# A change to a kernel

A Trainium2 kernel in raw Bass. Each change is traced through the code before it is run; then its result is given, and at the end why.

## The inputs

From the reference program:

~~~python
D_MODEL = 2048
BATCH = 1
SEQ = 256
DEPTH = 2
HEAD_DIM = 128
SB_HEADS = 6
RET_HEADS = 4
DSA_HEADS = 6
D_SB = SB_HEADS * HEAD_DIM
D_RET = RET_HEADS * HEAD_DIM
D_DSA = DSA_HEADS * HEAD_DIM
D_MIX = D_SB + D_RET + D_DSA
KV_RANK = 256
IDX_HEADS = 8
IDX_DIM = 64
IDX_SCALE = IDX_DIM ** -0.5 * IDX_HEADS ** -0.5
TOPK_MAX = 256
Q_BLOCK = 128
RET_CHUNK = 128
N_EXPERTS = 16
N_GROUPS = 4
EXPERTS_PER_GROUP = N_EXPERTS // N_GROUPS
TOP_K_EXPERTS = 2
D_FF_EXPERT = 512
LN_EPS = 1e-5
RMS_EPS = 1e-6
GN_EPS = 1e-6
DEEPNORM_ALPHA = (2 * DEPTH) ** 0.25
DEEPNORM_BETA = (8 * DEPTH) ** -0.25
SPLITS = (D_SB, D_SB, D_SB,
          D_RET, D_RET, D_RET, D_RET,
          D_DSA, KV_RANK, IDX_HEADS * IDX_DIM, IDX_DIM, IDX_HEADS)
D_IN = sum(SPLITS)
kernel_name = 'hybrid_sb_ret_dsa_grouped_moe_deepnorm'
_drawn_inputs = setup_inputs
def setup_inputs(seed: int = 0) -> dict:
    key = jax.random.key(seed)
    ks = jax.random.split(key, 16)
    f32 = jnp.float32
    nrm = lambda k, shp, sc: jax.random.normal(k, shp, f32) * sc
    return {
        'x': nrm(ks[0], (BATCH, SEQ, D_MODEL), 1.0),
        'w_in': nrm(ks[1], (DEPTH, D_MODEL, D_IN), D_MODEL ** -0.5),
        'w_kv_up': nrm(ks[2], (DEPTH, KV_RANK, DSA_HEADS * 2 * HEAD_DIM), KV_RANK ** -0.5),
        'kv_norm_g': 1.0 + nrm(ks[3], (DEPTH, KV_RANK), 0.02),
        'ret_gn_g': 1.0 + nrm(ks[4], (DEPTH, D_RET), 0.02),
        'w_o': nrm(ks[5], (DEPTH, D_MIX, D_MODEL), D_MIX ** -0.5 * DEEPNORM_BETA),
        'ln1_g': 1.0 + nrm(ks[6], (DEPTH, D_MODEL), 0.02),
        'ln1_b': nrm(ks[7], (DEPTH, D_MODEL), 0.02),
        'w_router': nrm(ks[8], (D_MODEL, N_EXPERTS), D_MODEL ** -0.5),
        'w_gate': nrm(ks[9], (DEPTH, N_EXPERTS, D_MODEL, D_FF_EXPERT), D_MODEL ** -0.5),
        'w_up': nrm(ks[10], (DEPTH, N_EXPERTS, D_MODEL, D_FF_EXPERT), D_MODEL ** -0.5),
        'w_down': nrm(ks[11], (DEPTH, N_EXPERTS, D_FF_EXPERT, D_MODEL), D_FF_EXPERT ** -0.5 * DEEPNORM_BETA),
        'ln2_g': 1.0 + nrm(ks[12], (DEPTH, D_MODEL), 0.02),
        'ln2_b': nrm(ks[13], (DEPTH, D_MODEL), 0.02),
    }
def setup_inputs(seed=0):
    import zlib
    import numpy as np
    out = dict(_drawn_inputs(seed))
    spreads = {}
    factors = {'kv_norm_g': 3.618}
    for name, (base, spread) in spreads.items():
        noise = np.random.default_rng([zlib.crc32(name.encode()), seed]).standard_normal(out[name].shape)
        drawn = base * np.exp(spread * noise) if base else spread * noise
        out[name] = __import__('jax').numpy.asarray(drawn.astype(out[name].dtype))
    for name, factor in factors.items():
        out[name] = (out[name] * factor).astype(out[name].dtype)
    return out
~~~

## The kernel

This version passes the check below. Parts that the changes do not touch are left out, as marked.

~~~python
from contextlib import ExitStack
import concourse.bass as bass
from concourse import mybir
F32 = mybir.dt.float32
I32 = mybir.dt.int32
U32 = mybir.dt.uint32
ALU = mybir.AluOpType
ACT = mybir.ActivationFunctionType
AX_X = mybir.AxisListType.X
P = 128
D_MODEL, SEQ, DEPTH = 2048, 256, 2
TILES = SEQ // P
HEAD_DIM = 128
SB_HEADS, RET_HEADS, DSA_HEADS = 6, 4, 6
KV_RANK, IDX_HEADS, IDX_DIM = 256, 8, 64
TOPK = min(256, SEQ // 4)
N_EXPERTS, N_GROUPS, D_FF = 16, 4, 512
PER_GROUP = N_EXPERTS // N_GROUPS
LN_EPS, RMS_EPS, GN_EPS = 1e-5, 1e-6, 1e-6
ALPHA = (2 * DEPTH) ** 0.25
SCALE = HEAD_DIM ** -0.5
IDX_SCALE = IDX_DIM ** -0.5 * IDX_HEADS ** -0.5
NEG = -1.0e30
TAKEN = -3.0e38
C_SBQ = 0
C_SBK = C_SBQ + SB_HEADS * HEAD_DIM
C_SBV = C_SBK + SB_HEADS * HEAD_DIM
C_RQ = C_SBV + SB_HEADS * HEAD_DIM
C_RK = C_RQ + RET_HEADS * HEAD_DIM
C_RV = C_RK + RET_HEADS * HEAD_DIM
C_RG = C_RV + RET_HEADS * HEAD_DIM
C_DQ = C_RG + RET_HEADS * HEAD_DIM
C_CKV = C_DQ + DSA_HEADS * HEAD_DIM
C_QI = C_CKV + KV_RANK
C_KI = C_QI + IDX_HEADS * IDX_DIM
C_W = C_KI + IDX_DIM
D_IN = C_W + IDX_HEADS
KT = D_MODEL // P
NW = 512
KU = 4
CHUNK_UNITS = KT // KU
RING = 8
CHUNKS = [10, 11, 9, 8, 0, 1, 2, 5, 6, 4, 7, 3]
WO_CHUNKS = D_MODEL // NW
IN_UNITS = len(CHUNKS) * CHUNK_UNITS
WO_UNITS = WO_CHUNKS * CHUNK_UNITS
EXPERT_UNITS = 3 * CHUNK_UNITS
MOE = IN_UNITS + WO_UNITS
SLOTS = P
ROWS = 2 * SEQ
COUNTS = 4 * N_EXPERTS + 2
OVER_W, OVER_X, OVER_PE, OVER_ACT, OVER_DVE, OVER_LINK = 16 * EXPERT_UNITS, 32, 10, 6, 5, 3
RT_END = 5 * D_MODEL + 8 * TILES * N_EXPERTS
PAIRS = N_EXPERTS // 2 - 1
PAIR_UNITS = 2 * EXPERT_UNITS
LAYER_UNITS = IN_UNITS + WO_UNITS + N_EXPERTS * EXPERT_UNITS
LAYER_TURNS = LAYER_UNITS // RING
FRONT_0 = MOE
FRONT_ODD = FRONT_0 + 2 * CHUNK_UNITS
BACK_EVEN = FRONT_ODD + 2 * CHUNK_UNITS
FRONT_EVEN = BACK_EVEN + CHUNK_UNITS
BACK_ODD = FRONT_EVEN + 2 * CHUNK_UNITS
LAST = PAIRS * PAIR_UNITS
BACK_LAST = BACK_EVEN + LAST + CHUNK_UNITS
TRI = 3 * P
MOST_OVERS = DEPTH * (ROWS // (SLOTS + 1))
T_ID = 0
T_SUM = T_ID + P
T_NONE = T_SUM + P
T_STRICT = T_NONE + P
T_NSTRICT = T_STRICT + P
T_CAUSAL = T_NSTRICT + P
T_DECAY = T_CAUSAL + P
T_COS = T_DECAY + RET_HEADS * TRI
T_SIN = T_COS + TILES * HEAD_DIM
T_RANK = T_SIN + TILES * HEAD_DIM
T_COLS = T_RANK + N_EXPERTS
T_SLOT = T_COLS
T_ALL = T_SLOT + SLOTS
WO_ORDER = [(n, q) for n in (0, 1) for q in (0, 3)] + [(n, q) for n in (0, 1) for q in (1, 2)]
WO_ORDER += [(n, q) for n in range(2, WO_CHUNKS) for q in (0, 3, 1, 2)]
def width(n):
    return min(NW, D_IN - n * NW)
# ... lines 84 to 134 left out
STEPS = plan()
DRAIN = {"qiT": "act", "ckvT": "dve", "kiT": "act", "idx": "act", "kv": "act", "dqT": "dve", "log": "dve",
         "pT": "act", "out": "dve", "sbT": "act", "z": "dve", "arg": "act", "sbo": "act", "rT": "dve",
         "rs": "dve", "ro": "dve", "ryT": "dve"}
FILLS = [s for s in STEPS if s[0] in DRAIN]
FILL_AT = {s: n for n, s in enumerate(FILLS)}
BANKS = 4
def reads(kind, h):
    return {"idx": [("qiT", h // 4), ("kiT", 0)], "kv": [("ckvT", 0)], "log": [("kv", h), ("dqT", h)],
            "out": [("pT", h)], "z": [("sbT", h)], "arg": [("sbT", h)], "rs": [("rT", h)],
            "sbo": [("arg", h)], "ro": [("rs", h)]}.get(kind, [])
DRAINS = {e: sum(DRAIN[s[0]] == e for s in FILLS) for e in ("act", "dve")}
DRAIN_AT = {s: sum(DRAIN[r[0]] == DRAIN[s[0]] for r in FILLS[:n + 1]) for n, s in enumerate(FILLS)}
ACT_LINKS = 16
DVE_LINKS = 164
POOL_LINKS = 7
XT_FILLS = TILES * KT // 4
NORMS = 4
(N_CKV, N_RET, N_LN1, N_LN2) = range(NORMS)
def trunk(nc, x, w_in, w_kv_up, kv_norm_g, ret_gn_g, w_o, ln1_g, ln1_b, w_router,
          w_gate, w_up, w_down, in_g, in_b, ln_cols, tables, out):
    with ExitStack() as ctx:
        def sb(name, *shape):
            return ctx.enter_context(nc.sbuf_tensor(name, [P, *shape], F32))
        def sem(name):
            return ctx.enter_context(nc.semaphore(name))
        ring = sb("ring", RING, KU, NW)
        xs = sb("xs", TILES, D_MODEL)
        xT = sb("xT", KT, SEQ)
# ... lines 164 to 167 left out
        wr = sb("wr", KT, N_EXPERTS)
# ... lines 169 to 176 left out
        st = sb("st", TILES, 4, 6)
        mv = sb("mv", TILES * RET_HEADS, 2)
        var = sb("var", TILES * RET_HEADS)
        rstd = sb("rstd", TILES * RET_HEADS)
        nt = sb("nt", TILES * RET_HEADS)
# ... lines 182 to 184 left out
        wts = sb("wts", 2, TILES)
        place = ctx.enter_context(nc.sbuf_tensor("place", [P, 2 * TILES], U32))
        overs = sb("overs", 1)
        counts = ctx.enter_context(nc.sbuf_tensor("counts", [P, COUNTS], I32))
# ... lines 189 to 196 left out
        xg = [proj[:, (2 + i) * D_MODEL:(3 + i) * D_MODEL] for i in range(2)]
# ... lines 198 to 204 left out
        yb = [yT[:, i * KT // 2:(i + 1) * KT // 2, :].rearrange("p k s -> p (k s)") for i in range(2)]
        pp = [ctx.enter_context(nc.psum_tensor(f"pp{i}", [P, NW], F32)) for i in range(4)]
        pb = [ctx.enter_context(nc.psum_tensor(f"pb{i}", [P, NW], F32)) for i in range(BANKS)]
# ... lines 208 to 216 left out
        xt_act = sem("xt_act")
        xt_dve = sem("xt_dve")
# ... lines 219 to 233 left out
        var_ready = sem("var_ready")
        root_ready = sem("root_ready")
        mix_added = sem("mix_added")
        normed = sem("normed")
# ... lines 238 to 256 left out
        back_in = [sem(f"back_in{i}") for i in range(2 * TILES)]
# ... lines 258 to 270 left out
        def freed(l, unit):
            return l * LAYER_UNITS + (RING + unit + 1)
        def wait_drained(eng, l, *steps):
            for which, semaphore in (("act", act_drained), ("dve", dve_drained)):
                at = [DRAIN_AT[s] for s in steps if DRAIN[s[0]] == which]
                if at:
                    eng.wait_ge(semaphore, l * DRAINS[which] + max(at))
        def wait_filled(eng, l, step):
            eng.wait_ge(filled, l * len(FILLS) + FILL_AT[step] + 1)
        def bank(step):
            return pb[FILL_AT[step] % BANKS]
        def wait_apart(eng, semaphore, value):
            eng.wait_ge(semaphore, value)
            eng.sem_inc(waited, 1)
        def col(c, t, n=P):
            return pr[:, t, c:c + n]
        def kvn(r):
            return cols(C_CKV + r * P)
        def cols(c):
            return pr[:, :, c:c + P]
        def xT_parts(i, f):
            t, k = f // (KT // 4), f % (KT // 4) * 4
            return [(xT[:, k + j, t * P:(t + 1) * P], pb[f % BANKS][:, j * P:(j + 1) * P],
                     ln_col[:, 2 * i, k + j:k + j + 1], ln_col[:, 2 * i + 1, k + j:k + j + 1]) for j in range(4)]
        x_sorted = nc.dram_tensor("x_sorted", (ROWS + SLOTS, D_MODEL), F32, kind="Internal").ap()
        y_sorted = nc.dram_tensor("y_sorted", (ROWS + SLOTS, D_MODEL), F32, kind="Internal").ap()
        def window(eng, e, table):
            return eng.value_load(counts[0:1, bass.ds(e + table * N_EXPERTS, 1)], min_val=0, max_val=ROWS)
        def tokens(eng, e):
            return eng.value_load(counts[0:1, bass.ds(e + N_EXPERTS, 1)], min_val=0, max_val=SEQ)
        def overs_before(eng, e):
            return eng.value_load(counts[0:1, bass.ds(e + 3 * N_EXPERTS, 1)], min_val=0, max_val=MOST_OVERS)
        def most_tokens(eng):
            return eng.value_load(counts[0:1, COUNTS - 2:COUNTS - 1], min_val=0, max_val=SEQ)
        block = ctx.enter_context(nc.Block())
        @block.sync
        def _(sp):
            for t in range(TILES):
                sp.dma_start(xs[:, t, :], x[0, t * P:(t + 1) * P, :]).then_inc(x_in[t], 16)
            sp.sem_inc(over_x, 16)
            with sp.Fori(0, DEPTH) as l:
                g = 0
                def unit(src, dst, base, g):
                    if g % RING == 0:
                        wait_apart(sp, slots_free, base + g + 1)
                    else:
                        sp.wait_ge(slots_free, base + g + 1)
                    sp.dma_start(dst, src).then_inc(unit_in[g % RING], 16)
# ... lines 319 to 329 left out
                def front(e, u, pair):
                    for i, w in enumerate((w_gate, w_up)):
                        for q in range(CHUNK_UNITS):
                            src = w[bass.ds(l * N_EXPERTS + e, 1), q * KU * P:(q + 1) * KU * P, :]
                            unit(src.rearrange("a (k p) n -> p (a k) n", p=P), ring[:, u % RING, :, :],
                                 l * LAYER_UNITS + pair * PAIR_UNITS, u)
                            u += 1
                def back(e, u, pair):
                    for c in range(WO_CHUNKS):
                        src = w_down[bass.ds(l * N_EXPERTS + e, 1), :, c * NW:(c + 1) * NW]
                        unit(src.rearrange("a (k p) n -> p (a k) n", p=P), ring[:, u % RING, :, :],
                             l * LAYER_UNITS + pair * PAIR_UNITS, u)
                        u += 1
# ... lines 343 to 353 left out
                with sp.If(most > SLOTS):
                    wait_apart(sp, slots_free, (l + 1) * LAYER_UNITS + RING)
                    wait_apart(sp, y_out, (l + 1) * (16 * N_EXPERTS) + 32)
                    with sp.Fori(0, N_EXPERTS) as e:
                        n = tokens(sp, e)
                        with sp.If(n > SLOTS):
                            m = overs_before(sp, e)
                            first = window(sp, e, 2)
                            sp.dma_start(xg[0], x_sorted[bass.ds(first, SLOTS), :]).then_inc(over_x, 16)
                            for i, w in enumerate((w_gate, w_up)):
                                for q in range(CHUNK_UNITS):
# ... lines 365 to 372 left out
                            wait_apart(sp, over_dve, (m + 1) * OVER_DVE)
                            sp.dma_start(y_sorted[bass.ds(first, SLOTS), :], yb[0]).then_inc(over_x, 16)
                            wait_apart(sp, over_w, (m + 1) * OVER_W)
                            wait_apart(sp, over_x, (m + 1) * OVER_X + 16)
            for t in range(TILES):
                sp.wait_ge(scaled, DEPTH * 2 * TILES + t + 1)
                sp.dma_start(out[0, t * P:(t + 1) * P, :], xs[:, t, :]).then_inc(out_done, 16)
            sp.wait_ge(out_done, 16 * TILES)
            sp.wait_ge(cols_in, 16 * (DEPTH + 1))
        @block.gpsimd
        def _(pool):
# ... lines 384 to 388 left out
            with pool.Fori(0, DEPTH) as l:
                def link(ins):
                    links[0] += 1
                    ins.then_inc(pool_link, 1)
                    pool.wait_ge(pool_link, l * POOL_LINKS + links[0])
                pool.wait_ge(chunk_out, l * len(CHUNKS) + 10)
                n = 0
                for c in (C_RQ, C_RK):
                    for t in range(TILES):
# ... lines 398 to 400 left out
                        half = HEAD_DIM // 2
                        def table(first, n):
                            return tab[:, first:first + n].unsqueeze(1).broadcast_to([P, RET_HEADS, n])
                        pool.tensor_tensor(a, v, table(T_COS + t * P, P), ALU.mult)
# ... lines 405 to 414 left out
                for t in range(TILES):
                    for c in range(2):
                        pool.indirect_dma_start(
                            x_sorted, bass.IndirectOffsetOnAxis(ap=place[:, c * TILES + t:c * TILES + t + 1], axis=0),
                            xs[:, t, :], None).then_inc(sorted_out, 16)
                wait_apart(pool, sorted_out, (l + 1) * 64)
                def load(e, par):
                    first = window(pool, e, 0)
                    wait_apart(pool, xw_filled, (l * N_EXPERTS + e) * 4)
                    pool.dma_start(xg[par], x_sorted[bass.ds(first, SLOTS), :]).then_inc(xg_in[par], 16)
                def store(e, par):
                    first = window(pool, e, 0)
                    n = l * N_EXPERTS + e
                    wait_apart(pool, y_copied, n * 4 + 6)
                    wait_apart(pool, y_out, n * 16 + 32)
                    pool.dma_start(y_sorted[bass.ds(first, SLOTS), :], yb[par]).then_inc(y_out, 16)
                for e in (1, 2):
                    load(e, e % 2)
# ... lines 433 to 451 left out
        def _(act):
            act.dma_start(ln_col[:, :, :], ln_cols[0]).then_inc(cols_in, 16)
            act.dma_start(ident, tables[:, T_ID:T_ID + P]).then_inc(ident_in, 16)
            act.dma_start(tab[:, P:T_COLS], tables[:, P:T_COLS]).then_inc(consts_in, 16)
            act.dma_start(wr[:, :, :], w_router.rearrange("(k p) e -> p k e", p=P)).then_inc(consts_in, 16)
            act.dma_start(ln_g, in_g[0:1].broadcast_to([P, D_MODEL])).then_inc(lnp_in, 16)
            act.dma_start(ln_b, in_b[0:1].broadcast_to([P, D_MODEL])).then_inc(lnp_in, 16)
            act.sem_inc(hT_ready, 1)
            act.sem_inc(xw_copied, 1)
            links = [0]
            with act.Fori(0, DEPTH) as l:
                def link(ins):
                    links[0] += 1
                    ins.then_inc(act_link, 1)
                    act.wait_ge(act_link, l * ACT_LINKS + links[0])
                def root(which, n):
                    act.wait_ge(var_ready, l * NORMS + which + 1)
                    link(act.activation(rstd[:, 0:n], var[:, 0:n], ACT.Ln))
                    act.activation(rstd[:, 0:n], rstd[:, 0:n], ACT.Exp, scale=-0.5).then_inc(root_ready, 1)
                def copy_xT(i):
                    act.wait_ge(cols_in, l * 16 + 16)
                    for f in range(0, XT_FILLS, 2):
                        act.wait_ge(xt_filled, l * (2 * XT_FILLS) + (i * XT_FILLS + f + 1))
                        for to, out_of, gain, bias in xT_parts(i, f):
                            last = act.activation(to, out_of, ACT.Identity, scale=gain, bias=bias)
                        last.then_inc(xt_act, 1)
                act.wait_ge(xt_filled, l * (2 * XT_FILLS) + 1)
                act.dma_start(kvup[:, :, :],
                              w_kv_up[bass.ds(l, 1)].rearrange("a (r p) n -> p (a r) n", p=P)).then_inc(layer_in, 16)
# ... lines 481 to 485 left out
                for kind, h in STEPS:
# ... lines 487 to 528 left out
                    elif kind == "z":
                        wait_filled(act, l, step)
                        link(act.activation(sba[:, h, :], bank(step)[:, 0:TRI], ACT.Abs))
                        link(act.activation(sba[:, h, :], sba[:, h, :], ACT.Exp, scale=-1.0))
                        act.activation(sba[:, h, :], sba[:, h, :], ACT.Ln, bias=1.0).then_inc(ln_ready, 1)
                    elif kind == "arg":
                        wait_filled(act, l, step)
                        act.activation(sba[:, h, :], bank(step)[:, 0:TRI], ACT.Exp).then_inc(act_drained, 1)
                    elif kind == "sbo":
                        wait_filled(act, l, step)
                        act.activation(yT[:, h, :], bank(step)[:, 0:SEQ], ACT.Copy).then_inc(act_drained, 1)
                    elif kind == "gn":
                        act.wait_ge(chunk_out, l * len(CHUNKS) + 11)
                        act.wait_ge(rot_ready, l + 1)
                        act.activation(sig_g, pr[:, :, C_RG:C_RG + RET_HEADS * P], ACT.Exp,
                                       scale=-1.0).then_inc(gexp_ready, 1)
                        root(N_RET, TILES * RET_HEADS)
                act.wait_ge(dve_drained, (l + 1) * DRAINS["dve"])
# ... lines 547 to 549 left out
                act.dma_start(slot, tables[:, T_SLOT:T_SLOT + SLOTS]).then_inc(slot_in, 16)
                root(N_LN1, TILES)
                copy_xT(1)
                act.wait_ge(scaled, l * (2 * TILES) + 2 * TILES)
                act.dma_start(ln_g, in_g[bass.ds(l + 1, 1)].broadcast_to([P, D_MODEL])).then_inc(lnp_in, 16)
                act.dma_start(ln_b, in_b[bass.ds(l + 1, 1)].broadcast_to([P, D_MODEL])).then_inc(lnp_in, 16)
                act.wait_ge(xt_act, (l + 1) * XT_FILLS)
                act.wait_ge(xt_dve, (l + 1) * XT_FILLS)
                act.dma_start(ln_col[:, :, :], ln_cols[bass.ds(l + 1, 1)].rearrange("a p i k -> p (a i) k")).then_inc(
                    cols_in, 16)
                act.wait_ge(rmax_ready, l + 1)
                act.activation(rt[:, 1], rt[:, 0], ACT.Exp).then_inc(rexp_ready, 1)
                def copy_window(e, par):
                    for f in range(4):
                        act.wait_ge(xw_filled, (l * N_EXPERTS + e) * 4 + (f + 5))
                        act.activation(xT[:, 4 * f:4 * f + 4, par * P:(par + 1) * P],
                                       pb[3][:, :].rearrange("p (k s) -> p k s", k=4), ACT.Copy).then_inc(xw_copied, 1)
                def front(e, par, u, pair, more=True):
                    if more:
                        copy_window(e + 1, 1 - par)
                    n = l * N_EXPERTS + e
                    act.wait_ge(slots_free, l * LAYER_UNITS + pair * PAIR_UNITS + (RING + u + CHUNK_UNITS))
                    act.wait_ge(hT_filled, n + 1)
                    act.activation(sg[par], pp[2 * par][:, :], ACT.Exp, scale=-1.0).then_inc(gate_exp, 1)
                def back(e, par):
                    act.wait_ge(hT_filled, l * N_EXPERTS + e + 3)
                    act.activation(hT[par], pb[0][:, :], ACT.Copy).then_inc(hT_ready, 1)
                copy_window(0, 0)
                front(0, 0, FRONT_0, 0, more=False)
# ... lines 579 to 589 left out
                with act.If(most > SLOTS):
                    with act.Fori(0, N_EXPERTS) as e:
                        n = tokens(act, e)
                        with act.If(n > SLOTS):
                            m = overs_before(act, e)
                            for f in range(4):
                                act.wait_ge(over_pe, m * OVER_PE + (f + 1))
                                act.activation(xT[:, 4 * f:4 * f + 4, 0:P],
                                               pb[3][:, :].rearrange("p (k s) -> p k s", k=4),
                                               ACT.Copy).then_inc(over_act, 1)
                            act.wait_ge(over_pe, m * OVER_PE + 5)
                            act.activation(sg[0], pp[0][:, :], ACT.Exp, scale=-1.0).then_inc(over_act, 1)
                            act.wait_ge(over_pe, m * OVER_PE + 6)
                            act.activation(hT[0], pb[0][:, :], ACT.Copy).then_inc(over_act, 1)
                root(N_LN2, TILES)
            assert links[0] == ACT_LINKS, links
        @block.tensor
        def _(pe):
            pe.sem_inc(slots_free, RING)
            pe.sem_inc(hT_filled, 2)
            pe.sem_inc(xw_filled, 4)
            pe.wait_ge(ident_in, 16)
            mm = pe.matmul
            with pe.Fori(0, DEPTH) as l:
                def transpose_x(i):
                    for f in range(XT_FILLS):
                        t, k = f // (KT // 4), f % (KT // 4) * 4
                        if k == 0:
                            pe.wait_ge(normed, l * (2 * TILES) + (i * TILES + t + 1))
                            if i == 0:
                                pe.wait_ge(x_in[t], 16)
                        if f >= BANKS:
                            pe.wait_ge((xt_act, xt_dve)[f % 2], l * XT_FILLS + ((i * XT_FILLS + f - BANKS) // 2 + 1))
                        for j in range(4):
                            last = pe.transpose(pb[f % BANKS][:, j * P:(j + 1) * P],
                                                xs[:, t, (k + j) * P:(k + j + 1) * P], ident)
                        last.then_inc(xt_filled, 1)
                def project_out(u):
                    n, q = WO_ORDER[u]
                    if n >= 2 and q == 0:
                        pe.wait_ge(mix_added, l * WO_CHUNKS + n - 1)
                    i = (IN_UNITS + u) % RING
                    pe.wait_ge(unit_in[i], l * (16 * LAYER_TURNS) + 16 * ((IN_UNITS + u) // RING + 1))
                    for t in range(TILES):
                        for kk in range(KU):
                            last = mm(pp[2 * (n % 2) + t][:, :], yT[:, q * KU + kk, t * P:(t + 1) * P],
                                      ring[:, i, kk, :], start=(q == 0 and kk == 0), stop=(q == 2 and kk == KU - 1))
                    last.then_inc(slots_free, 1)
                transpose_x(0)
                pe.wait_ge(xt_act, l * XT_FILLS + XT_FILLS // 2)
                pe.wait_ge(xt_dve, l * XT_FILLS + XT_FILLS // 2)
                for kind, h in STEPS:
                    step = (kind, h)
                    if kind in DRAIN:
                        f = FILL_AT[step]
                        wait_drained(pe, l, *FILLS[max(f - BANKS, 0):max(f - BANKS + 1, 0)], *reads(kind, h))
                        b = bank(step)
                    if kind == "proj":
                        c, q = h // CHUNK_UNITS, h % CHUNK_UNITS
                        w = width(CHUNKS[c])
                        if q == 0 and c >= 2:
                            pe.wait_ge(chunk_out, l * len(CHUNKS) + c - 1)
                        slot = h % RING
                        pe.wait_ge(unit_in[slot], l * (16 * LAYER_TURNS) + 16 * (h // RING + 1))
                        for t in range(TILES):
                            for kk in range(KU):
                                k = q * KU + kk
                                last = mm(pp[2 * (c % 2) + t][:, 0:w], xT[:, k, t * P:(t + 1) * P],
                                          ring[:, slot, kk, 0:w], start=(k == 0), stop=(k == KT - 1))
                        last.then_inc(slots_free, 1)
                    elif kind == "wo":
                        if h == 0:
# ... lines 662 to 680 left out
                    elif kind == "idx":
                        r = slice(IDX_DIM * (h % 2), IDX_DIM * (h % 2) + IDX_DIM)
                        c = C_QI + (h // 2) * P
                        mm(b[:, 0:P], pr[r, 0, c:c + P], dkv[r, 1, 0:P], start=True, stop=True)
                        mm(b[:, P:TRI], pr[r, 1, c:c + P], dkv[r, 1, 0:SEQ], start=True, stop=True).then_inc(filled, 1)
                    elif kind == "kv":
                        pe.wait_ge(layer_in, l * 48 + 48)
# ... lines 688 to 700 left out
                    elif kind == "log":
                        q = cols(C_DQ + h * P)
                        mm(b[:, 0:P], q[:, 0, :], dkv[:, h % 2, 0:P], start=True, stop=True)
                        mm(b[:, P:TRI], q[:, 1, :], dkv[:, h % 2, 0:SEQ], start=True, stop=True).then_inc(filled, 1)
                    elif kind == "pT":
                        pe.wait_ge(p_ready, l * DSA_HEADS + h + 1)
# ... lines 707 to 709 left out
                    elif kind == "out":
                        mm(b[:, 0:P], dkv[:, h % 2, 2 * P:3 * P], dp[:, h % 2, 0:P], start=True, stop=True)
                        mm(b[:, P:SEQ], dkv[:, h % 2, 2 * P:3 * P], dp[:, h % 2, P:SEQ], start=True, stop=False)
                        mm(b[:, P:SEQ], dkv[:, h % 2, 3 * P:4 * P], dp[:, h % 2, SEQ:TRI],
                           start=False, stop=True).then_inc(filled, 1)
                    elif kind in ("sbT", "rT"):
                        if kind == "sbT":
# ... lines 717 to 739 left out
                    elif kind == "sbo":
# ... lines 741 to 743 left out
                        mm(b[:, P:SEQ], col(C_SBV + h * P, 1), sba[:, h, SEQ:TRI], start=False,
                           stop=True).then_inc(filled, 1)
                    elif kind == "ro":
                        pe.wait_ge(chunk_out, l * len(CHUNKS) + 11)
# ... lines 748 to 750 left out
                        mm(b[:, P:SEQ], a[:, SEQ:TRI], col(C_RV + h * P, 1), start=False,
                           stop=True).then_inc(filled, 1)
                    elif kind == "ryT":
                        pe.wait_ge(gn_ready, l + 1)
                        for j in range(4):
                            last = pe.transpose(b[:, j * P:(j + 1) * P],
                                                ro[:, j % 2, (2 * h + j // 2) * P:(2 * h + j // 2 + 1) * P], ident)
                        last.then_inc(filled, 1)
                transpose_x(1)
                pe.wait_ge(xt_act, (l + 1) * XT_FILLS)
                pe.wait_ge(xt_dve, (l + 1) * XT_FILLS)
                for t in range(TILES):
                    for k in range(KT):
                        last = mm(pb[1][:, t * N_EXPERTS:(t + 1) * N_EXPERTS], xT[:, k, t * P:(t + 1) * P], wr[:, k, :],
                                  start=(k == 0), stop=(k == KT - 1))
                last.then_inc(route_filled, 1)
                pe.wait_ge(chosen, l + 1)
                b = pb[2]
                mm(b[:, 0:N_EXPERTS], tab[:, T_STRICT:T_STRICT + P], rt[:, 2, 0, :], start=True, stop=True)
                mm(b[:, N_EXPERTS:2 * N_EXPERTS], tab[:, T_STRICT:T_STRICT + P], rt[:, 2, 1, :], start=True, stop=True)
                mm(b[:, 2 * N_EXPERTS:3 * N_EXPERTS], tab[:, T_NONE:T_NONE + P], rt[:, 2, 0, :], start=True, stop=True)
# ... lines 772 to 775 left out
                def window_part(e, par, f):
                    n = l * N_EXPERTS + e
                    if f == 0:
                        pe.wait_ge(xg_in[par], landed(e, par))
                    pe.wait_ge(xw_copied, n * 4 + (f + 1))
                    for j in range(4):
                        k = 4 * f + j
                        last = pe.transpose(pb[3][:, j * P:(j + 1) * P], xg[par][:, k * P:(k + 1) * P], ident)
                    last.then_inc(xw_filled, 1)
                def landed(e, par):
                    if par:
                        return l * (16 * N_EXPERTS // 2) + (e - 1) * 8 + 16
                    return l * (16 * (N_EXPERTS // 2 - 1)) + e * 8
                def wait_unit(u, pair):
                    pe.wait_ge(unit_in[u % RING], l * (16 * LAYER_TURNS) + pair * (16 * PAIR_UNITS // RING)
                               + 16 * (u // RING + 1))
                def front(e, par, u, pair, more=True):
                    n = l * N_EXPERTS + e
                    pe.wait_ge(xw_copied, n * 4 + 5)
# ... lines 795 to 806 left out
                def turn(e, par):
                    n = l * N_EXPERTS + e
                    pe.wait_ge(h_ready, n + 3)
                    pe.wait_ge(hT_ready, n + 1)
                    for k in range(4):
                        last = pe.transpose(pb[0][:, k * P:(k + 1) * P], sg[par][:, k * P:(k + 1) * P], ident)
                    last.then_inc(hT_filled, 1)
                def back(e, par, u, pair):
                    n = l * N_EXPERTS + e
                    pe.wait_ge(hT_ready, n + 2)
                    for c in range(WO_CHUNKS):
                        pe.wait_ge(y_copied, n * 4 + (c + 1))
                        wait_unit(u + c, pair)
                        for k in range(KU):
                            last = mm(pb[1 + c % 2][:, :], hT[par][:, k * P:(k + 1) * P],
                                      ring[:, (u + c) % RING, k, :], start=(k == 0), stop=(k == KU - 1))
                        last.then_inc(slots_free, 1)
# ... lines 824 to 883 left out
        def _(dve):
# ... lines 885 to 889 left out
            with dve.Fori(0, DEPTH) as l:
                def link(ins, alone=False):
                    links[0] += 1
                    ins.then_inc(dve_link, 1)
                    if alone:
                        wait_apart(dve, dve_link, l * DVE_LINKS + links[0])
                    else:
                        dve.wait_ge(dve_link, l * DVE_LINKS + links[0])
                def ask_root(n, variance, eps):
                    dve.tensor_scalar(var[:, 0:n], variance, eps, None, ALU.add).then_inc(var_ready, 1)
                def take_root(which, n):
                    dve.wait_ge(root_ready, l * NORMS + which + 1)
                    link(dve.tensor_tensor(nt[:, 0:n], rstd[:, 0:n], rstd[:, 0:n], ALU.mult))
                    link(dve.tensor_tensor(nt[:, 0:n], nt[:, 0:n], var[:, 0:n], ALU.mult))
                    link(dve.tensor_scalar(nt[:, 0:n], nt[:, 0:n], -0.5, 1.5, ALU.mult, ALU.add))
                    link(dve.tensor_tensor(rstd[:, 0:n], rstd[:, 0:n], nt[:, 0:n], ALU.mult))
                def layer_norm(which):
                    for t in range(TILES):
                        last = dve.bn_aggr(mv[:, t, :], st[:, t, :, :].rearrange("p a b -> p (a b)"))
                    link(last)
                    ask_root(TILES, mv[:, 0:TILES, 1], LN_EPS)
                    take_root(which, TILES)
                    for t in range(TILES):
                        dve.tensor_scalar(xs[:, t, :], xs[:, t, :], mv[:, t, 0:1], rstd[:, t:t + 1],
                                          ALU.subtract, ALU.mult).then_inc(normed, 1)
                def scale(i):
                    dve.wait_ge(cols_in, l * 16 + 16)
                    for f in range(1, XT_FILLS, 2):
                        dve.wait_ge(xt_filled, l * (2 * XT_FILLS) + (i // TILES * XT_FILLS + f + 1))
                        for to, out_of, gain, bias in xT_parts(i // TILES, f):
                            last = dve.tensor_scalar(to, out_of, gain, bias, ALU.mult, ALU.add)
                        last.then_inc(xt_dve, 1)
                    dve.wait_ge(lnp_in, l * 64 + 16 * i + 32)
                    dve.wait_ge(normed, l * (2 * TILES) + (i + TILES))
                    for t in range(TILES):
                        link(dve.tensor_tensor(xs[:, t, :], xs[:, t, :], ln_g, ALU.mult))
                        last = dve.tensor_tensor(xs[:, t, :], xs[:, t, :], ln_b, ALU.add)
                        last.then_inc(scaled, 1)
                    dve.wait_ge(scaled, l * (2 * TILES) + (i + TILES))
                scale(0)
                dve.wait_ge(consts_in, 32)
                for kind, h in STEPS:
# ... lines 932 to 985 left out
                    elif kind == "log":
                        wait_filled(dve, l, step)
                        dve.scalar_tensor_tensor(dp[:, h % 2, :], bank(step)[:, 0:TRI], SCALE, sel[:, :],
                                                 ALU.mult, ALU.add).then_inc(dve_drained, 1)
                        wait_drained(dve, l, step)
                        for t, (a, b) in enumerate(((0, P), (P, TRI))):
# ... lines 992 to 1003 left out
                    elif kind == "z":
                        dve.wait_ge(ln_ready, l * SB_HEADS + h + 1)
                        dve.scalar_tensor_tensor(sba[:, h, :], bank(step)[:, 0:TRI], 0.0, sba[:, h, :],
                                                 ALU.max, ALU.add).then_inc(dve_drained, 1)
                        wait_drained(dve, l, step)
                        diag = sba[:, h, :].rearrange("p (b j) -> p b j", b=3)[:, 0:3:2, :]
# ... lines 1010 to 1054 left out
                for n in range(WO_CHUNKS):
# ... lines 1056 to 1061 left out
                    for t in range(TILES):
                        last = dve.bn_stats(st[:, t, n, :], xs[:, t, n * NW:(n + 1) * NW])
                link(last, alone=True)
                layer_norm(N_LN1)
                scale(TILES)
                dve.wait_ge(route_filled, l + 1)
                lg, pe_, c1, c2, c3, gr, m1, m2 = (rt[:, i] for i in range(8))
                link(dve.tensor_copy(lg, pb[1][:, 0:TILES * N_EXPERTS].rearrange("p (t e) -> p t e", t=TILES)))
                link(dve.tensor_reduce(nt[:, 0:TILES], lg, AX_X, ALU.max))
                dve.tensor_tensor(lg, lg, nt[:, 0:TILES].unsqueeze(2).broadcast_to([P, TILES, N_EXPERTS]),
                                  ALU.subtract).then_inc(rmax_ready, 1)
                dve.wait_ge(rexp_ready, l + 1)
                link(dve.tensor_reduce(nt[:, 0:TILES], pe_, AX_X, ALU.add))
                link(dve.reciprocal(nt[:, 0:TILES], nt[:, 0:TILES]))
                link(dve.tensor_tensor(pe_, pe_, nt[:, 0:TILES].unsqueeze(2).broadcast_to([P, TILES, N_EXPERTS]),
                                       ALU.mult))
                pg = pe_.rearrange("p t (g e) -> p t g e", g=N_GROUPS)
                def part(v, i):
                    return v[:, :, i * N_GROUPS:(i + 1) * N_GROUPS]
# ... lines 1081 to 1092 left out
                def best(value, order, mask, n, tmp):
                    def over(v):
                        return v.unsqueeze(2).broadcast_to([P, TILES, n])
                    link(dve.tensor_reduce(nt[:, 0:2], value, AX_X, ALU.max))
                    link(dve.tensor_tensor(mask, value, over(nt[:, 0:2]), ALU.is_equal))
                    link(dve.tensor_tensor(mask, mask, order, ALU.mult))
                    link(dve.tensor_reduce(nt[:, 2:4], mask, AX_X, ALU.max))
                    link(dve.tensor_tensor(mask, mask, over(nt[:, 2:4]), ALU.is_equal))
# ... lines 1101 to 1114 left out
                link(dve.tensor_tensor(wts[:, 1, :], nt[:, 0:2], nt[:, 2:4], ALU.mult))
                dve.tensor_tensor(c1, m1, m2, ALU.add).then_inc(chosen, 1)
                dve.wait_ge(counted, l + 1)
                cn = rt[:, 3:5].rearrange("p i t e -> p (i t e)")
                def part16(i):
                    return cn[:, i * N_EXPERTS:(i + 1) * N_EXPERTS]
# ... lines 1121 to 1152 left out
                def front(e, par, u, pair):
                    n = l * N_EXPERTS + e
                    dve.wait_ge(gate_exp, n + 1)
                    dve.tensor_scalar(sg[par], sg[par], 1.0, None, ALU.add).then_inc(moe_link, 1)
                    dve.wait_ge(moe_link, n * 3 + 1)
                    dve.reciprocal(sg[par], sg[par]).then_inc(moe_link, 1)
                    dve.wait_ge(moe_link, n * 3 + 2)
                    dve.tensor_tensor(sg[par], sg[par], pp[2 * par][:, :], ALU.mult).then_inc(moe_link, 1)
                    dve.wait_ge(moe_link, n * 3 + 3)
                    dve.wait_ge(slots_free, l * LAYER_UNITS + pair * PAIR_UNITS + (RING + u + 2 * CHUNK_UNITS))
                    dve.tensor_tensor(sg[par], sg[par], pp[2 * par + 1][:, :], ALU.mult).then_inc(h_ready, 1)
                def back(e, par, u, pair):
                    n = l * N_EXPERTS + e
                    dve.wait_ge(y_out, n * 16 + 16)
                    for c in range(4):
                        dve.wait_ge(slots_free, l * LAYER_UNITS + pair * PAIR_UNITS + (RING + u + c + 1))
                        dve.tensor_copy(yb[par][:, c * NW:(c + 1) * NW], pb[1 + c % 2][:, :]).then_inc(y_copied, 1)
                front(0, 0, FRONT_0, 0)
                dve.wait_ge(sorted_out, (l + 1) * 64)
# ... lines 1172 to 1182 left out
                with dve.If(most > SLOTS):
                    with dve.Fori(0, N_EXPERTS) as e:
                        many = tokens(dve, e)
                        with dve.If(many > SLOTS):
                            m = overs_before(dve, e)
                            dve.wait_ge(over_act, m * OVER_ACT + 5)
                            dve.tensor_scalar(sg[0], sg[0], 1.0, None, ALU.add).then_inc(over_link, 1)
                            dve.wait_ge(over_link, m * OVER_LINK + 1)
                            dve.reciprocal(sg[0], sg[0]).then_inc(over_link, 1)
                            dve.wait_ge(over_link, m * OVER_LINK + 2)
                            dve.tensor_tensor(sg[0], sg[0], pp[0][:, :], ALU.mult).then_inc(over_link, 1)
                            dve.wait_ge(over_link, m * OVER_LINK + 3)
                            dve.tensor_tensor(sg[0], sg[0], pp[1][:, :], ALU.mult).then_inc(over_dve, 1)
                            for c in range(4):
                                dve.wait_ge(over_pe, m * OVER_PE + (c + 7))
                                dve.tensor_copy(yb[0][:, c * NW:(c + 1) * NW], pb[1 + c % 2][:, :]).then_inc(over_dve, 1)
                for t in range(TILES):
                    for c in range(2):
                        dve.wait_ge(back_in[2 * t + c], (l + 1) * 16)
                        link(dve.scalar_tensor_tensor(xs[:, t, :], (xg, yb)[t][c], wts[:, c, t:t + 1], xs[:, t, :],
                                                      ALU.mult, ALU.add))
                    for n in range(WO_CHUNKS):
                        last = dve.bn_stats(st[:, t, n, :], xs[:, t, n * NW:(n + 1) * NW])
                link(last, alone=True)
                layer_norm(N_LN2)
            assert links[0] == DVE_LINKS, links
            dve.wait_ge(lnp_in, DEPTH * 64 + 32)
            dve.wait_ge(normed, DEPTH * 2 * TILES + TILES)
            for t in range(TILES):
                dve.tensor_tensor(xs[:, t, :], xs[:, t, :], ln_g, ALU.mult).then_inc(dve_link, 1)
                dve.wait_ge(dve_link, DEPTH * DVE_LINKS + t + 1)
                dve.tensor_tensor(xs[:, t, :], xs[:, t, :], ln_b, ALU.add).then_inc(scaled, 1)
def constants():
    import numpy as np
# ... lines 1217 to 1240 left out
INPUTS = ["x", "w_in", "w_kv_up", "kv_norm_g", "ret_gn_g", "w_o", "ln1_g", "ln1_b", "w_router",
          "w_gate", "w_up", "w_down"]
def norms(inputs):
    import numpy as np
    n = np.full((1, D_MODEL), 0, inputs["ln2_g"].dtype)
    in_g = np.concatenate([np.ones_like(n), inputs["ln2_g"]])
    in_b = np.concatenate([n, inputs["ln2_b"]])
    first = [np.concatenate([inputs[k], n]) for k in ("ln1_g", "ln1_b")]
    cols = np.stack([a.reshape(DEPTH + 1, KT, P).transpose(0, 2, 1) for a in (in_g, in_b, *first)], 2)
    return {"in_g": in_g, "in_b": in_b, "ln_cols": np.ascontiguousarray(cols)}
def kernel(**inputs):
# ... lines 1252 to 1257 left out
    for name in INPUTS + list(laid):
# ... lines 1259 to 1264 left out
        args[name] = nc.dram_tensor(f"in_{name}", a.shape, F32, kind="ExternalInput").ap()
    args["out"] = nc.dram_tensor("result", (1, SEQ, D_MODEL), F32, kind="ExternalOutput").ap()
# ... lines 1267 to 1270 left out
~~~

## The check

Each version is built for the chip and then run in the instruction-level simulator with its race detector on. The run must end, and the outputs must be finite and agree with the reference within bounds. A version can fail by a data race, a semaphore race, a deadlock, NaN or inf, wrong values, a read of memory that it has not written, or a refusal by the build. The simulator fills memory that was never written with NaN and refuses most reads of bytes that still belong to an earlier tile.

## Change 1, to the kernel above

~~~diff
--- before.py
+++ after.py
@@ -145,12 +145,16 @@
             "sbo": [("arg", h)], "ro": [("rs", h)]}.get(kind, [])
 DRAINS = {e: sum(DRAIN[s[0]] == e for s in FILLS) for e in ("act", "dve")}
 DRAIN_AT = {s: sum(DRAIN[r[0]] == DRAIN[s[0]] for r in FILLS[:n + 1]) for n, s in enumerate(FILLS)}
-ACT_LINKS = 16
-DVE_LINKS = 164
+ACT_LINKS = 17
+DVE_LINKS = 170
 POOL_LINKS = 7
 XT_FILLS = TILES * KT // 4
-NORMS = 4
-(N_CKV, N_RET, N_LN1, N_LN2) = range(NORMS)
+XT_BY = (("act",) * 4 + ("act", "dve") * 2, ("act", "dve") * 4)
+NORMS = 5
+(N_CKV, N_RET, N_LN1, N_LN2_0, N_LN2_1) = range(NORMS)
+def xt_count(e, i, f):
+    return sum(by == e for by in (XT_BY[0] + XT_BY[1])[:i * XT_FILLS + f + 1])
+XT_COPIES = {e: xt_count(e, 1, XT_FILLS - 1) for e in ("act", "dve")}
 def trunk(nc, x, w_in, w_kv_up, kv_norm_g, ret_gn_g, w_o, ln1_g, ln1_b, w_router,
           w_gate, w_up, w_down, in_g, in_b, ln_cols, tables, out):
     with ExitStack() as ctx:
@@ -288,6 +292,10 @@
             return cols(C_CKV + r * P)
         def cols(c):
             return pr[:, :, c:c + P]
+        def wait_xt(eng, l, i, first, last):
+            for e, semaphore in (("act", xt_act), ("dve", xt_dve)):
+                if e in XT_BY[i][first:last + 1]:
+                    eng.wait_ge(semaphore, l * XT_COPIES[e] + xt_count(e, i, last))
         def xT_parts(i, f):
             t, k = f // (KT // 4), f % (KT // 4) * 4
             return [(xT[:, k + j, t * P:(t + 1) * P], pb[f % BANKS][:, j * P:(j + 1) * P],
@@ -464,13 +472,13 @@
                     links[0] += 1
                     ins.then_inc(act_link, 1)
                     act.wait_ge(act_link, l * ACT_LINKS + links[0])
-                def root(which, n):
+                def root(which, n, first=0):
                     act.wait_ge(var_ready, l * NORMS + which + 1)
-                    link(act.activation(rstd[:, 0:n], var[:, 0:n], ACT.Ln))
-                    act.activation(rstd[:, 0:n], rstd[:, 0:n], ACT.Exp, scale=-0.5).then_inc(root_ready, 1)
+                    link(act.activation(rstd[:, first:n], var[:, first:n], ACT.Ln))
+                    act.activation(rstd[:, first:n], rstd[:, first:n], ACT.Exp, scale=-0.5).then_inc(root_ready, 1)
                 def copy_xT(i):
                     act.wait_ge(cols_in, l * 16 + 16)
-                    for f in range(0, XT_FILLS, 2):
+                    for f in [f for f in range(XT_FILLS) if XT_BY[i][f] == "act"]:
                         act.wait_ge(xt_filled, l * (2 * XT_FILLS) + (i * XT_FILLS + f + 1))
                         for to, out_of, gain, bias in xT_parts(i, f):
                             last = act.activation(to, out_of, ACT.Identity, scale=gain, bias=bias)
@@ -553,8 +561,7 @@
                 act.wait_ge(scaled, l * (2 * TILES) + 2 * TILES)
                 act.dma_start(ln_g, in_g[bass.ds(l + 1, 1)].broadcast_to([P, D_MODEL])).then_inc(lnp_in, 16)
                 act.dma_start(ln_b, in_b[bass.ds(l + 1, 1)].broadcast_to([P, D_MODEL])).then_inc(lnp_in, 16)
-                act.wait_ge(xt_act, (l + 1) * XT_FILLS)
-                act.wait_ge(xt_dve, (l + 1) * XT_FILLS)
+                wait_xt(act, l, 1, 0, XT_FILLS - 1)
                 act.dma_start(ln_col[:, :, :], ln_cols[bass.ds(l + 1, 1)].rearrange("a p i k -> p (a i) k")).then_inc(
                     cols_in, 16)
                 act.wait_ge(rmax_ready, l + 1)
@@ -601,7 +608,8 @@
                             act.activation(sg[0], pp[0][:, :], ACT.Exp, scale=-1.0).then_inc(over_act, 1)
                             act.wait_ge(over_pe, m * OVER_PE + 6)
                             act.activation(hT[0], pb[0][:, :], ACT.Copy).then_inc(over_act, 1)
-                root(N_LN2, TILES)
+                root(N_LN2_0, 1)
+                root(N_LN2_1, 2, first=1)
             assert links[0] == ACT_LINKS, links
         @block.tensor
         def _(pe):
@@ -619,7 +627,7 @@
                             if i == 0:
                                 pe.wait_ge(x_in[t], 16)
                         if f >= BANKS:
-                            pe.wait_ge((xt_act, xt_dve)[f % 2], l * XT_FILLS + ((i * XT_FILLS + f - BANKS) // 2 + 1))
+                            wait_xt(pe, l, i, f - BANKS, f - BANKS)
                         for j in range(4):
                             last = pe.transpose(pb[f % BANKS][:, j * P:(j + 1) * P],
                                                 xs[:, t, (k + j) * P:(k + j + 1) * P], ident)
@@ -636,8 +644,6 @@
                                       ring[:, i, kk, :], start=(q == 0 and kk == 0), stop=(q == 2 and kk == KU - 1))
                     last.then_inc(slots_free, 1)
                 transpose_x(0)
-                pe.wait_ge(xt_act, l * XT_FILLS + XT_FILLS // 2)
-                pe.wait_ge(xt_dve, l * XT_FILLS + XT_FILLS // 2)
                 for kind, h in STEPS:
                     step = (kind, h)
                     if kind in DRAIN:
@@ -652,6 +658,8 @@
                         slot = h % RING
                         pe.wait_ge(unit_in[slot], l * (16 * LAYER_TURNS) + 16 * (h // RING + 1))
                         for t in range(TILES):
+                            if h == 0:
+                                wait_xt(pe, l, 0, t * KT // 4, (t + 1) * KT // 4 - 1)
                             for kk in range(KU):
                                 k = q * KU + kk
                                 last = mm(pp[2 * (c % 2) + t][:, 0:w], xT[:, k, t * P:(t + 1) * P],
@@ -757,11 +765,10 @@
                                                 ro[:, j % 2, (2 * h + j // 2) * P:(2 * h + j // 2 + 1) * P], ident)
                         last.then_inc(filled, 1)
                 transpose_x(1)
-                pe.wait_ge(xt_act, (l + 1) * XT_FILLS)
-                pe.wait_ge(xt_dve, (l + 1) * XT_FILLS)
                 for t in range(TILES):
+                    wait_xt(pe, l, 1, t * KT // 4, (t + 1) * KT // 4 - 1)
                     for k in range(KT):
-                        last = mm(pb[1][:, t * N_EXPERTS:(t + 1) * N_EXPERTS], xT[:, k, t * P:(t + 1) * P], wr[:, k, :],
+                        last = mm(pp[0][:, t * N_EXPERTS:(t + 1) * N_EXPERTS], xT[:, k, t * P:(t + 1) * P], wr[:, k, :],
                                   start=(k == 0), stop=(k == KT - 1))
                 last.then_inc(route_filled, 1)
                 pe.wait_ge(chosen, l + 1)
@@ -897,12 +904,12 @@
                         dve.wait_ge(dve_link, l * DVE_LINKS + links[0])
                 def ask_root(n, variance, eps):
                     dve.tensor_scalar(var[:, 0:n], variance, eps, None, ALU.add).then_inc(var_ready, 1)
-                def take_root(which, n):
+                def take_root(which, n, first=0):
                     dve.wait_ge(root_ready, l * NORMS + which + 1)
-                    link(dve.tensor_tensor(nt[:, 0:n], rstd[:, 0:n], rstd[:, 0:n], ALU.mult))
-                    link(dve.tensor_tensor(nt[:, 0:n], nt[:, 0:n], var[:, 0:n], ALU.mult))
-                    link(dve.tensor_scalar(nt[:, 0:n], nt[:, 0:n], -0.5, 1.5, ALU.mult, ALU.add))
-                    link(dve.tensor_tensor(rstd[:, 0:n], rstd[:, 0:n], nt[:, 0:n], ALU.mult))
+                    link(dve.tensor_tensor(nt[:, first:n], rstd[:, first:n], rstd[:, first:n], ALU.mult))
+                    link(dve.tensor_tensor(nt[:, first:n], nt[:, first:n], var[:, first:n], ALU.mult))
+                    link(dve.tensor_scalar(nt[:, first:n], nt[:, first:n], -0.5, 1.5, ALU.mult, ALU.add))
+                    link(dve.tensor_tensor(rstd[:, first:n], rstd[:, first:n], nt[:, first:n], ALU.mult))
                 def layer_norm(which):
                     for t in range(TILES):
                         last = dve.bn_aggr(mv[:, t, :], st[:, t, :, :].rearrange("p a b -> p (a b)"))
@@ -914,7 +921,7 @@
                                           ALU.subtract, ALU.mult).then_inc(normed, 1)
                 def scale(i):
                     dve.wait_ge(cols_in, l * 16 + 16)
-                    for f in range(1, XT_FILLS, 2):
+                    for f in [f for f in range(XT_FILLS) if XT_BY[i // TILES][f] == "dve"]:
                         dve.wait_ge(xt_filled, l * (2 * XT_FILLS) + (i // TILES * XT_FILLS + f + 1))
                         for to, out_of, gain, bias in xT_parts(i // TILES, f):
                             last = dve.tensor_scalar(to, out_of, gain, bias, ALU.mult, ALU.add)
@@ -1066,7 +1073,7 @@
                 scale(TILES)
                 dve.wait_ge(route_filled, l + 1)
                 lg, pe_, c1, c2, c3, gr, m1, m2 = (rt[:, i] for i in range(8))
-                link(dve.tensor_copy(lg, pb[1][:, 0:TILES * N_EXPERTS].rearrange("p (t e) -> p t e", t=TILES)))
+                link(dve.tensor_copy(lg, pp[0][:, 0:TILES * N_EXPERTS].rearrange("p (t e) -> p t e", t=TILES)))
                 link(dve.tensor_reduce(nt[:, 0:TILES], lg, AX_X, ALU.max))
                 dve.tensor_tensor(lg, lg, nt[:, 0:TILES].unsqueeze(2).broadcast_to([P, TILES, N_EXPERTS]),
                                   ALU.subtract).then_inc(rmax_ready, 1)
@@ -1196,15 +1203,28 @@
                             for c in range(4):
                                 dve.wait_ge(over_pe, m * OVER_PE + (c + 7))
                                 dve.tensor_copy(yb[0][:, c * NW:(c + 1) * NW], pb[1 + c % 2][:, :]).then_inc(over_dve, 1)
-                for t in range(TILES):
-                    for c in range(2):
-                        dve.wait_ge(back_in[2 * t + c], (l + 1) * 16)
-                        link(dve.scalar_tensor_tensor(xs[:, t, :], (xg, yb)[t][c], wts[:, c, t:t + 1], xs[:, t, :],
-                                                      ALU.mult, ALU.add))
+                def combine(t, c):
+                    dve.wait_ge(back_in[2 * t + c], (l + 1) * 16)
+                    link(dve.scalar_tensor_tensor(xs[:, t, :], (xg, yb)[t][c], wts[:, c, t:t + 1], xs[:, t, :],
+                                                  ALU.mult, ALU.add))
+                def ask_norm(t):
                     for n in range(WO_CHUNKS):
                         last = dve.bn_stats(st[:, t, n, :], xs[:, t, n * NW:(n + 1) * NW])
-                link(last, alone=True)
-                layer_norm(N_LN2)
+                    link(last, alone=True)
+                    link(dve.bn_aggr(mv[:, t, :], st[:, t, :, :].rearrange("p a b -> p (a b)")))
+                    dve.tensor_scalar(var[:, t:t + 1], mv[:, t, 1:2], LN_EPS, None, ALU.add).then_inc(var_ready, 1)
+                def take_norm(which, t):
+                    take_root(which, t + 1, first=t)
+                    dve.tensor_scalar(xs[:, t, :], xs[:, t, :], mv[:, t, 0:1], rstd[:, t:t + 1],
+                                      ALU.subtract, ALU.mult).then_inc(normed, 1)
+                combine(0, 0)
+                combine(0, 1)
+                ask_norm(0)
+                combine(1, 0)
+                take_norm(N_LN2_0, 0)
+                combine(1, 1)
+                ask_norm(1)
+                take_norm(N_LN2_1, 1)
             assert links[0] == DVE_LINKS, links
             dve.wait_ge(lnp_in, DEPTH * 64 + 32)
             dve.wait_ge(normed, DEPTH * 2 * TILES + TILES)
~~~

### Trace

1. The diff, hunk by hunk.
- Constants: `ACT_LINKS` 17, `DVE_LINKS` 170, `NORMS` 5, new `XT_BY`, `xt_count`, `XT_COPIES`; `N_LN2` becomes `N_LN2_0` and `N_LN2_1`.
- `wait_xt`: waits on `xt_act` and `xt_dve`.
- `root`, `copy_xT`: column range of `var`/`rstd`; list of fills taken by ACT.
- ACT before the `ln_col` load: `wait_xt` replaces two waits. ACT layer end: two roots.
- PE `transpose_x`: the bank-reuse wait. Two waits after `transpose_x(0)` removed; `wait_xt` added per `t` at proj `h == 0`.
- PE routing: waits per `t`, output moved from `pb[1]` to `pp[0]`.
- DVE `take_root`, `scale`: column range; list of fills.
- DVE `lg` copy reads `pp[0]`.
- DVE layer end: `combine`, `ask_norm`, `take_norm` replace the joint norm.

2. Counts. `XT_FILLS` is 2*16//4 = 8. `XT_BY[0]` is act for f = 0,1,2,3,4,6 and dve for 5,7. `XT_BY[1]` alternates. `XT_COPIES` is therefore act 6+4 = 10, dve 2+4 = 6. ACT increments `xt_act` once per listed fill, 10 per layer; DVE increments `xt_dve` 6 per layer. The multipliers in `wait_xt` match.

3. Bank reuse in `transpose_x`. For i=0, f=4,5,6,7 wait for copies of f=0,1,2,3, all ACT: counts 1,2,3,4. For i=1 they wait act 7, dve 3, act 8, dve 4, which are exactly the increments for f=0,1,2,3. Can this lock? ACT takes f=4 after `xt_filled` 5, which PE reaches after ACT's first copy; DVE takes f=5 at 6; ACT f=6 at 7; DVE f=7 at 8. Each needs only earlier copies, so the chain advances.

4. Is xT complete when proj reads it? `t * KT // 4` gives 0 and 4. At `h == 0`, t=0 waits act l*10+4, f=0..3 (token columns 0:128, all sixteen k). t=1 waits act l*10+6 and dve l*6+2. The matmul with t reads only `xT[:, k, t*P:(t+1)*P]`. Units with h > 0 come later on PE and need nothing more. Which step is first in `STEPS` lies in `plan`, left out; every printed fill kind depends on projected data, and `unit_in[slot]` consumes units by h, so unit 0 precedes them.

5. The removed waits also protected `pb` for the first four fills, since `FILLS[max(f - BANKS, 0):max(f - BANKS + 1, 0)]` is empty for f < 4. The t=1 wait at `h == 0` covers all eight copies, on PE, before those fills. That gap is filled.

6. Routing. t=0 waits act 6+2 = 8 and dve 2+2 = 4; t=1 waits 10 and 6. Starting t=0 early would have overwritten `pb[1]` while f=5 was still unread there, which the move to `pp[0]` avoids. Who used `pp[0]` last? `project_out` with n=2 wrote it, t=0. Its reader is DVE's add into xs in lines partly left out, signalled through `mix_added`. Those xs values feed `bn_stats` and the norm; `transpose_x(1)` waits `normed`, so the add is over before PE reaches routing. The second group's `start` on columns 16:32 clears has_written bits over the whole bank (the Trainium skill, "PSUM — Partial Sum Buffer"), but the first group has finished accumulating and its data stays.

7. Reader of the route: `dve.tensor_copy(lg, pp[0]...)` after `route_filled`. The next write of `pp[0]` is the expert gate matmul, later in PE order than `pe.wait_ge(chosen, l + 1)`, and `chosen` follows the linked copy. `b = pb[2]`, written after `chosen`, held f=2 and f=6, both ACT, covered by act 10. DVE reading PSUM alone is legal.

8. ACT before loading `ln_col`: act l*10+10 and dve l*6+6, both layer totals. All readers of the old gains are done.

9. `scale`: for i=0 the DVE list is [5,7], for i=1 [1,3,5,7]. Each ends on f=7 with `xt_filled` at 8 or 16, so PE has read all of xs before `xs * ln_g` writes it.

10. Link counts. The old ending had 4 combines, 1 stats, 1 aggregate and 4 root links: 10. The new one has 4 combines, 2×2 in `ask_norm`, 2×4 in `take_root`: 16. 164+6 = 170. `root` holds one link and is called once more: 17. Both asserts hold, and the final `DEPTH * DVE_LINKS + t + 1` follows.

11. `var_ready` per layer: CKV, RET, LN1, then one for each `ask_norm`: 5. `root_ready`: 5. ACT waits l*5+4 then l*5+5. DVE's `take_norm(N_LN2_0, 0)` waits `root_ready` l*5+4 before `ask_norm(1)` increments again, so increments are in step. Call sites for CKV and RET on DVE are left out, but they use the shared `NORMS` name.

12. Data of the split norm. t=0 uses `var[:, 0:1]`, `rstd[:, 0:1]`, `nt[:, 0:1]`, `mv[:, 0]`; t=1 uses column 1 of each. Does a later op read an unfinished write? `st` to `bn_aggr` passes `link(last, alone=True)`; `mv` to `var` passes a link; `var` reaches `take_root` through ACT's `root_ready`; `rstd` is linked before it is a scalar operand. The Trainium skill, "VectorE: DVE Perf Modes", warns that the drain alone does not make such a read safe; each edge here has a wait. The old LN1 readers of `rstd` ended before `scale(TILES)` passed its `normed` wait. `mv[:, t, 1:2]` is a [P,1] operand, legal.

13. `normed` increments: 1 per `take_norm`, as before 2 per norm. Next layer's PE waits (l=1) are 5 for t=0 and 6 for t=1. If the opening value is 2 (the initial increment is in left-out lines, though the closing `DEPTH * 2 * TILES + TILES` implies it), then 2+2+1 = 5 is t=0 of LN2.

14. What runs earlier now? PE can transpose xs t=0 of the next layer while DVE still does `combine(1, 1)`. PE reads `xs[:, 0]`, DVE writes `xs[:, 1]`: disjoint. It writes `pb[0..3]`; their last readers fed the y stores that `back_in` returns, and `normed` comes after `back_in` for t=0. Does t=0's `back_in` cover all experts? The load lines are left out, but any token's rows may belong to any expert, and DVE itself made the y copies earlier in its order, with `y_copied`/`over_dve`; ACT's `pb` copies fed those matmuls.

15. Could the next projection overwrite `xg` or `yb` still being combined? `xg` in `proj` is read by `combine(0, c)`, linked before `normed` t=0. `yb` in `yT` is read by `combine(1, c)`; chunk 0 cannot finish before t=1 transposes, which wait for t=1's `normed`. Early matmuls touch only PSUM. ACT runs its second root before `copy_xT(0)`, and that root needs only DVE and `back_in`, so no cycle forms.

16. Weighing: no step left a fault. The riskiest access is the early PE work on t=0 of the next layer with the removed full waits; `wait_xt(pe, l, 0, t * KT // 4, (t + 1) * KT // 4 - 1)` closes it. The routing bank move is closed by `normed` and `chosen`. What remains is hidden lines. The forecast is a pass.

Verdict before the run: it passes the check (chance of passing: 88 in 100).

### Result

The version passed the check.

## Why change 1 passed

A near version failed with a data race:

~~~text
PsumBankConflict: PSUM bank conflict (core 0): PE WRITE(pb1) and the earlier DVE READ(pb1) both use PSUM bank 5, partitions 0-31, and nothing orders them: the earlier instruction is DVE instruction #240 and engine PE is only synchronized with DVE instructions through #236.
[cut]
~~~

From that version to this one:

~~~diff
--- before.py
+++ after.py
@@ -769,5 +769,5 @@
                     wait_xt(pe, l, 1, t * KT // 4, (t + 1) * KT // 4 - 1)
                     for k in range(KT):
-                        last = mm(pb[1][:, t * N_EXPERTS:(t + 1) * N_EXPERTS], xT[:, k, t * P:(t + 1) * P], wr[:, k, :],
+                        last = mm(pp[0][:, t * N_EXPERTS:(t + 1) * N_EXPERTS], xT[:, k, t * P:(t + 1) * P], wr[:, k, :],
                                   start=(k == 0), stop=(k == KT - 1))
                 last.then_inc(route_filled, 1)
@@ -1074,5 +1074,5 @@
                 dve.wait_ge(route_filled, l + 1)
                 lg, pe_, c1, c2, c3, gr, m1, m2 = (rt[:, i] for i in range(8))
-                link(dve.tensor_copy(lg, pb[1][:, 0:TILES * N_EXPERTS].rearrange("p (t e) -> p t e", t=TILES)))
+                link(dve.tensor_copy(lg, pp[0][:, 0:TILES * N_EXPERTS].rearrange("p (t e) -> p t e", t=TILES)))
                 link(dve.tensor_reduce(nt[:, 0:TILES], lg, AX_X, ALU.max))
                 dve.tensor_tensor(lg, lg, nt[:, 0:TILES].unsqueeze(2).broadcast_to([P, TILES, N_EXPERTS]),
~~~

The routing matmul is where it could most easily have broken. The change replaces two full waits with `wait_xt(pe, l, 1, t * KT // 4, (t + 1) * KT // 4 - 1)`, so token tile 0 starts when fills 0 to 3 are copied, while fills 4 to 7 may still sit unread in `pb[0]` to `pb[3]`. The line that keeps this right writes to another bank: `mm(pp[0][:, t * N_EXPERTS:(t + 1) * N_EXPERTS], ...`, read back by `dve.tensor_copy(lg, pp[0]...)`.

The near version wrote `pb[1]` there. Fills 1 and 5 use that bank, and DVE copies both. In layer 0, t=0 waits for `xt_dve` 4, which is fill 3; fill 5 is DVE's fifth copy. Each fill takes four `tensor_scalar` instructions, so #236 is likely the last for fill 3 and #240 the last for fill 5, which fits "only synchronized with DVE instructions through #236". The rule, that a PE write and a DVE read of one bank need an order, comes from the message and from the Trainium skill's PSUM page.

In the kernel before the change, PE waited for all of `xt_act` and `xt_dve` first. `pp[0]`'s earlier reader comes before `normed`, through the residual sums, and `chosen` guards its next write.

The trace in hindsight. The forecast was right. Step 6 decided it: an early t=0 "would have overwritten `pb[1]` while f=5 was still unread there", which is the near version's fault, and it traced `pp[0]`'s old reader back through `normed`. Step 7 closed the bank's next write with `chosen`. The recount agrees: totals of 10 and 6, routing waits of act 8, dve 4, then act 10, dve 6, links 170 and 17. Left-out lines carry step 4 (order of `STEPS`), part of step 6 (the residual add), step 13 (the opening value of `normed`) and step 14 (the `back_in` loads). The pass settles these for the simulator's check; it settles nothing about the chip.

To carry over. When a full wait is split so that work can start on the first tile, list the PSUM banks that the later tiles' unread results still hold, and check that the early write's bank is not among them.
